# A change to a kernel

A Trainium2 kernel in Tile. Each change is traced through the code before it is run; then its result is given, and at the end why.

## The inputs

From the reference program:

~~~python
D_MODEL = 1024
BATCH = 1
SEQ = 1024
DEPTH = 1
DEC_BATCH = 1
DEC_SEQ = 64
PAST_LEN = 128
CHUNK = 64
PLE_DIM = 256
W_A = D_MODEL
N_BLOCKS_A = 16
BLOCK_A = W_A // N_BLOCKS_A
CONV_W = 4
LRU_C = 8.0
N_HEADS_B = 16
HEAD_DIM = 64
W_B = N_HEADS_B * HEAD_DIM
Q_BLOCK = 128
N_BRANCH = 2
D_IN_TOTAL = 2 * W_A + 4 * W_B + N_HEADS_B + N_BRANCH * D_MODEL
EPS = 1e-6
kernel_name = "hawk_fox_parallel_stream_step"
_drawn_inputs = setup_inputs
def setup_inputs(seed: int = 0) -> dict:
    key = jax.random.key(seed)
    ks = jax.random.split(key, 32)
    f32 = jnp.float32
    nrm = lambda k, shape, s=1.0: (jax.random.normal(k, shape, f32) * s)
    u_a = jax.random.uniform(ks[20], (DEPTH, W_A), f32, minval=0.9, maxval=0.999)
    a0 = u_a ** (1.0 / LRU_C)
    return {
        "x_prompt": nrm(ks[0], (BATCH, SEQ, D_MODEL)),
        "x_sample": nrm(ks[1], (DEC_BATCH, DEC_SEQ, D_MODEL)),
        "p_prompt": nrm(ks[2], (DEPTH, BATCH, SEQ, PLE_DIM)),
        "p_sample": nrm(ks[3], (DEPTH, DEC_BATCH, DEC_SEQ, PLE_DIM)),
        "cache_k": nrm(ks[4], (DEPTH, DEC_BATCH, PAST_LEN, N_HEADS_B, HEAD_DIM)),
        "cache_v": nrm(ks[5], (DEPTH, DEC_BATCH, PAST_LEN, N_HEADS_B, HEAD_DIM)),
        "cache_logf": jax.nn.log_sigmoid(3.0 + nrm(ks[6], (DEPTH, DEC_BATCH, PAST_LEN, N_HEADS_B))),
        "state_h": nrm(ks[7], (DEPTH, DEC_BATCH, W_A), 0.5),
        "state_conv": nrm(ks[8], (DEPTH, DEC_BATCH, CONV_W - 1, W_A)),
        "w_in": nrm(ks[9], (DEPTH, D_MODEL, D_IN_TOTAL), D_MODEL ** -0.5),
        "conv_w": nrm(ks[10], (DEPTH, CONV_W, W_A), 0.5),
        "conv_b": nrm(ks[11], (DEPTH, W_A), 0.01),
        "w_rg_a": nrm(ks[12], (DEPTH, N_BLOCKS_A, BLOCK_A, BLOCK_A), BLOCK_A ** -0.5),
        "b_rg_a": nrm(ks[13], (DEPTH, W_A), 0.01),
        "w_rg_x": nrm(ks[14], (DEPTH, N_BLOCKS_A, BLOCK_A, BLOCK_A), BLOCK_A ** -0.5),
        "b_rg_x": nrm(ks[15], (DEPTH, W_A), 0.01),
        "a_param": jnp.log(a0) - jnp.log1p(-a0),
        "b_f": 3.0 + nrm(ks[16], (DEPTH, N_HEADS_B), 0.5),
        "w_branch": nrm(ks[17], (DEPTH, N_BRANCH, W_A, D_MODEL), W_A ** -0.5),
        "w_o": nrm(ks[18], (DEPTH, D_MODEL, D_MODEL), D_MODEL ** -0.5),
        "g_pre": 1.0 + nrm(ks[19], (DEPTH, D_MODEL), 0.01),
        "g_post": 1.0 + nrm(ks[21], (DEPTH, D_MODEL), 0.01),
        "w_ple_gate": nrm(ks[22], (DEPTH, D_MODEL, D_MODEL), D_MODEL ** -0.5),
        "w_ple_proj": nrm(ks[23], (DEPTH, PLE_DIM, D_MODEL), PLE_DIM ** -0.5),
        "g_ple": 1.0 + nrm(ks[24], (DEPTH, D_MODEL), 0.01),
    }
def setup_inputs(seed=0):
    import zlib
    import numpy as np
    out = dict(_drawn_inputs(seed))
    spreads = {}
    factors = {'cache_logf': 14.419,
     'b_rg_a': 46.096,
     'b_rg_x': 42.548,
     'g_pre': 5.664,
     'g_post': 42.057,
     'g_ple': 64.0,
     'state_conv': 2.946,
     'conv_b': 5.969}
    for name, (base, spread) in spreads.items():
        noise = np.random.default_rng([zlib.crc32(name.encode()), seed]).standard_normal(out[name].shape)
        drawn = base * np.exp(spread * noise) if base else spread * noise
        out[name] = __import__('jax').numpy.asarray(drawn.astype(out[name].dtype))
    for name, factor in factors.items():
        out[name] = (out[name] * factor).astype(out[name].dtype)
    return out
~~~

## The kernel

This version passes the check below. Parts that the changes do not touch are left out, as marked.

~~~python
import heapq
from collections import deque
from contextlib import nullcontext
import concourse.bass as bass
import concourse.tile as tile
from concourse import mybir
F32 = mybir.dt.float32
F32R = mybir.dt.float32r
AF = mybir.ActivationFunctionType
ALU = mybir.AluOpType
AX = mybir.AxisListType
P = 128
D = 1024
KT = D // P
SEQ = 1024
DEC = 64
T = SEQ + DEC
NBLK = SEQ // P
PAST = 128
NH = 16
HD = 64
NP = NH // 2
PLE = 256
EPS = 1e-6
NEG = -1e30
C_XA, C_GA, C_Q, C_K, C_V, C_GB, C_FL, C_MA, C_MB = (
    0, 1024, 2048, 3072, 4096, 5120, 6144, 6160, 7184)
CH = [(0, 364), (364, 364), (728, 360)]
VCH = [(0, 346), (346, 346), (692, 348)]
HT = T // 2
CW = HT // 2
PLAIN = 2
MORE = 3
W_SC = 1092
GC = 364
HOP_PE, HOP = 250.0, 90.0
D_MAX, D_INV, D_LO, D_Y, D_YS = (240.0, 1.035), 160.0, (130.0, 1.1), 420.0, 230.0
A_EXP, A_HI, A_LO, A_ST, A_W = (450.0, 0.85), (150.0, 0.88), 380.0, 470.0, 1060.0
G_NORM = (260.0, 0.84)
G_DMA = 860.0
D_W = 1240.0
def MARGIN(ahead_by):
    return min(max(600.0 - 60.0 * ahead_by, -300.0), 600.0)
AHEAD = 4000
WAKE = 36
GA_EARLY = (1, 3, 5)
LN1P = [1.0 / 15, 1.0 / 13, 1.0 / 11, 1.0 / 9, 1.0 / 7, 1.0 / 5, 1.0 / 3]
class Pool:
    def __init__(self, tc, **kw):
        self.guard = tc.tile_pool(**kw)
        self.pool = self.guard.__enter__()
    def tile(self, *a, **kw):
        return self.pool.tile(*a, **kw)
    def close(self):
        self.guard.__exit__(None, None, None)
def hybrid_step(tc, a, o):
    nc = tc.nc
    PSUM = bass.MemoryType.PSUM
    act, dve, pool, pe, sp = nc.scalar, nc.vector, nc.gpsimd, nc.tensor, nc.sync
    def sb(name, bufs=1, side=None):
        kw = {"side": side} if side else {}
        return Pool(tc, name=name, bufs=bufs, reuse_waits="tile", **kw)
    def ps(name, bufs=1):
        return Pool(tc, name=name, bufs=bufs, space=PSUM, reuse_waits="tile")
    def f(ap):
        return ap.bitcast(F32)
    def copy_act(out, in_, scale=1.0):
        return act.activation(out=out, in_=in_, func=AF.Copy, scale=scale)
    def sub(eng, out, in0, in1):
        return eng.tensor_tensor(out=out, in0=in0, in1=in1, op=ALU.subtract)
    dram = Pool(tc, name="dram", bufs=1, space=bass.MemoryType.DRAM)
    d_rows = dram.tile([NH, 6, SEQ], F32, name="d_rows")
    d_cs = dram.tile([NH, 2, PAST + DEC], F32, name="d_cs")
    d_cq = dram.tile([2, NH, DEC], F32, name="d_cq")
    d_ma = dram.tile([KT, P, T], F32, name="d_ma")
    d_mb = dram.tile([KT, P, T], F32, name="d_mb")
    d_y = dram.tile([NP, P, T], F32, name="d_y")
    d_gb = dram.tile([KT, P, T], F32, name="d_gb")
    d_ga = dram.tile([KT, P, T], F32, name="d_ga")
    d_x = [dram.tile([P, T], F32, name=f"d_x{k}") for k in range(2)]
    d_mix = dram.tile([KT, P, T], F32, name="d_mix")
    d_q = dram.tile([2, NP, P, T], F32, name="d_q")
    d_k = dram.tile([2, NP, P, T], F32, name="d_k")
    d_b12 = dram.tile([2, P, 4, HT], F32, name="d_b12")
    NW = D // 2
    d_w = dram.tile([4, P, 4 * NW], F32, name="d_w")
    def copy_weights(n):
        i, j = n // 2, n % 2
        tc.keep_in_program_order(sp.dma_start(
            d_w[n].rearrange("p (k n) -> p k n", k=4),
            a["w_o"][i * NW:(i + 1) * NW, j * NW:(j + 1) * NW].rearrange("(k p) n -> p k n", p=P)))
    cst = sb("cst")
    warm = cst.tile([P, 1], F32, name="warm")
    dve.memset(warm[:, :], 1.0)
    act.activation(out=warm[:, :], in_=warm[:, :], func=AF.Sqrt)
    ident = cst.tile([P, P], F32, name="ident")
    pool.memset(ident[:, :], 1.0)
    pool.affine_select(out=ident[:, :], in_=ident[:, :], compare_op=ALU.is_equal, fill=0.0,
                       base=0, pattern=[[-1, P]], channel_multiplier=1)
    mask_s = cst.tile([P, PAST + DEC], F32, name="mask_s")
    pool.memset(mask_s[:, :], 0.0)
    for j in range(2):
        m = mask_s[j * HD:(j + 1) * HD, PAST:]
        pool.affine_select(out=m, in_=m, compare_op=ALU.is_ge, fill=NEG,
                           base=0, pattern=[[-1, DEC]], channel_multiplier=1)
    ones = cst.tile([P, P], F32, name="ones")
    pool.memset(ones[:, :], 1.0)
    vt = cst.tile([P, 96], F32, name="vt")
    sp4 = cst.tile([P, KT], F32, name="sp4")
    nsp8 = cst.tile([P, KT], F32, name="nsp8")
    fin = cst.tile([P, 8, KT], F32, name="fin")
    small = sb("small", bufs=2)
    def tiny(n, name, w=1, tag=None):
        return small.tile([P, w], F32, name=name, tag=tag or name)[:n, :]
    def rstd_of(ss, out, scale, tmp=None, rest=None):
        n = ss.shape[0]
        v, y, t = tmp or [tiny(n, f"r_{c}") for c in "vyt"]
        if rest is None:
            dve.tensor_scalar(out=v, in0=ss, scalar1=scale, scalar2=EPS, op0=ALU.mult, op1=ALU.add)
        else:
            dve.scalar_tensor_tensor(out=v, in0=ss, scalar=scale, in1=rest, op0=ALU.mult, op1=ALU.add)
        act.activation(out=y, in_=v, func=AF.Sqrt)
        dve.reciprocal(out=y, in_=y)
# ... lines 124 to 127 left out
    def half_log1p_exp_neg_abs(pl, x, w, name):
# ... lines 129 to 132 left out
        dve.reciprocal(out=s, in_=s)
# ... lines 134 to 449 left out
    at = 0
# ... lines 451 to 635 left out
    def running_sums():
# ... lines 637 to 656 left out
        pe.matmul(tot_p, ones[:, :P], lf2[:, :nb], start=True, stop=True)
        pe.matmul(cs_p, tri[:, :], lp[:, :], start=True, stop=True)
        pe.matmul(cs_p2[:DEC, :], ones[:, :DEC], lp[:, :], start=True, stop=False)
# ... lines 660 to 672 left out
        for j in (2, 3):
            pool.tensor_copy(cr[:, j, :], ones[:NH, :P])
# ... lines 675 to 882 left out
    booked = {"A": [], "D": [], "G": []}
# ... lines 884 to 887 left out
    def book(engine, at, ns, do=None):
        busy = booked[engine]
        while busy and busy[0][1] < now[0] - 20000.0:
            busy.pop(0)
        i = 0
        while i < len(busy) and busy[i][0] < at + ns:
            at = max(at, busy[i][1])
            i += 1
        busy.insert(i, (at, at + ns))
        if do is not None:
            serial[0] += 1
            heapq.heappush(agenda, (at, serial[0], do))
        return at + ns + HOP
# ... lines 901 to 923 left out
    def book_split():
        if ahead and ahead[0][2] is None:
# ... lines 926 to 933 left out
                look_ahead()
            at = book("A", now[0] + 5000.0, A_W, lambda: copy_act(wh[:, :, :], raw))
            book("D", at, D_W, low)
    def filler():
        left = deque()
        nxt = first_fill
        while True:
            if nxt is None:
                look_ahead()
                if not ahead or ahead[0][0][0] != "r":
                    return
                nxt = ahead.popleft()[:3:2]
            (_, dst), w = nxt
            nxt = None
            book_split()
            def evac(c, t0, n, z, dst=dst):
                late = n_halves[0] == 4
                s = wpool.tile([P, GC], F32, name="st")
                def do():
                    if late:
                        copy_act(s[:, :n], z)
                    else:
                        spill(dst, t0, n, z, s)
                    left.popleft()
                at = book("A", now[0] + 497.0 + HOP_PE, A_ST, do)
                left.append(at)
                if late:
                    book("G", at, G_DMA, lambda: pool.dma_start(dst[:, t0:t0 + n], s[:, :n]))
            for _ in panel_steps(mm, *w, xs, evac):
                spent(497.0)
                if len(left) > 1:
                    catch_up(left[0])
                yield True
    def load_v(p, i, tag="v_raw"):
        raw = p2.tile([P, SEQ if tag == "pb" else SEQ // 2], F32, name=tag, tag=tag, bufs=4 if tag == "pb" else 1)
        raw = raw[:, :SEQ // 2].rearrange("q (b d) -> q b d", d=P)
        b = slice(4 * i, 4 * i + 4)
        sp.dma_start(raw, o["v_prompt"][i * SEQ // 2:(i + 1) * SEQ // 2, p * P:(p + 1) * P].rearrange(
            "(b q) d -> q b d", q=P))
        for j in range(2):
            if i == 0:
                heads_v[2 * p + j] = p2.tile([P, NBLK, 2, HD], F32R, name="vv", tag="vv", bufs=3)
            vv = heads_v[2 * p + j]
            src = raw[:, :, j * HD:(j + 1) * HD]
            at = now[0] + (8000.0 if p else 20000.0) + 3000.0 * j
            at = book("G", at, 360.0, lambda vv=vv, src=src: pool.tensor_copy(vv[:, b, 0, :], src))
            def low(vv=vv, src=src):
                sub(pool, vv[:, b, 1, :], src, f(vv[:, b, 0, :]))
                n_halves[0] += p == 0
            book("G", at, 740.0, low)
    n_halves = [0]
    heads_v = {}
    smp = {}
    smp_at = {}
    def load_sample(p):
        cols = slice(p * P, (p + 1) * P)
        t = {n: p2.tile(s, F32, name=n, tag=n, bufs=1) for n, s in (("kc", [P, P]),)}
        sp.dma_start(t["kc"][:, :], a["cache_k"][:, cols])
        sp.dma_start(v_smp[:, 0, :], a["cache_v"][:, cols])
        sp.dma_start(v_smp[:DEC, 1, :], o["v_sample"][:, cols])
        sp.dma_start(f(cs_k[2:6, :]), d_cs[2 * p:2 * p + 2].rearrange("h s t -> (h s) t"))
        sp.dma_start(f(cs_q[:2, :]).rearrange("s (h t) -> s h t", h=2), d_cq[:, 2 * p:2 * p + 2, :])
        t["ks"] = [p2.tile([P, LS], F32R, name=f"ks{i}", tag=f"ks{i}", bufs=1) for i in "hl"]
        for i in range(2):
            sp.dma_start(f(t["ks"][i][:, PAST:]), d_k[i, p][:, SEQ:])
            for j in range(2):
                js = slice(j * HD, (j + 1) * HD)
                sp.dma_start(f(qs[i][js, js]), d_q[i, p][js, SEQ:])
        smp[p] = t
        smp_at[p] = now[0] + (12000.0 if p else 24000.0)
        vs = t["vs"] = p2.tile([P, 2, 2, P], F32R, name="vs", tag="vs", bufs=1)
        at = book("G", smp_at[p], 490.0, lambda: pool.tensor_copy(vs[:, :, 0, :], v_smp[:, :, :]))
        t["vs_at"] = book("G", at, 740.0, lambda: sub(pool, vs[:, :, 1, :], v_smp[:, :, :], f(vs[:, :, 0, :])))
    def tiny2(name):
        return p2.tile([P, 1], F32, name=name, tag=name, bufs=12 if name == "nm" else 8)[:, :]
    def lowest(s, w, out, m, least=-NEG):
        nm = tiny2("nm")
        return nm, book("D", now[0] + HOP_PE, per(D_MAX, w), lambda: dve.tensor_tensor_reduce(
            out=out, in0=s[:, :w], in1=m, scale=-1.0, scalar=least, op0=ALU.add, op1=ALU.min, accum_out=nm))
    def softmax(at, nm, n, pr):
# ... lines 1014 to 1020 stand in the diff
        n = 256 * q2 + (par + 1) * P
        return n, n // 2 if q2 >= 2 else n
    nm_first = {}
    def scores(x, i, pr):
        h, q2 = units[x]
        t = heads[h]
        half, par = divmod(i, 2)
        n, w = width(q2, par)
        q0 = (2 * q2 + par) * P
        c = slice(half * w, (half + 1) * w)
        s = p2s.tile([P, 512], F32, name="s", tag="s")
        pe.matmul(s[:, :w], t["q1"][:, q0:q0 + P], t["k1"][:, c], start=True, stop=False)
        pe.matmul(s[:, :w], t["q2"][:HD + 4, q0:q0 + P], t["k2"][:HD + 4, c], start=False, stop=True)
        spent(logits_ns(w))
        nm, at = lowest(s, w, pr[:, c], mask[:, SEQ - n + c.start:SEQ - n + c.stop],
                        nm_first.pop((x, par)) if half else -NEG)
        if c.stop < n:
            nm_first[x, par] = nm
            return at, at
        return at, softmax(at, nm, n, pr)
    turned, turned_by = {}, {}
    n_diag = [0]
    def turn_ns(n):
        return 110.0 * n - 85.0
    def logits_ns(w):
        return max(w / 2.4 + 17, 60) + max(w / 2.4 + 17, 111)
    def turn(u, g, q2, pr):
        tp = p2t.tile([P, 512], F32, name="tp2", tag="tp2")
        last = g == q2
        blocks = [(2 * g + j, par) for j in range(2) for par in range(2)]
        if last:
            blocks = [(2 * g + 1, 1), (2 * g, 0), (2 * g, 1)]
            th, tl = diag[n_diag[0] % 3]
            n_diag[0] += 1
        else:
            th = p2.tile([P, 512], F32R, name="th", tag="th", bufs=3)
            tl = p2.tile([P, 512], F32R, name="tl", tag="tl", bufs=3)
        n = P * len(blocks)
        for i, (kb, par) in enumerate(blocks):
            pe.transpose(tp[:, i * P:(i + 1) * P], pr[par][:, kb * P:(kb + 1) * P], ident[:, :])
        spent(turn_ns(len(blocks)))
        turned[u, g] = (th, tl)
        def high():
            turned_by[u, g] = copy_act(th[:, :n], tp[:, :n])
        at = book("A", now[0] + HOP_PE, per(A_HI, n), high)
        return book("D", at, per(D_LO, n), lambda: sub(dve, tl[:, :n], tp[:, :n], f(th[:, :n])))
    pvs = {}
    lo_free = [0.0]
    def values(u, g, h, q2):
        vv = heads_v[h]
        if g == 0:
            pvs[u] = pv_half()
        pv = pvs[u]
        th, tl = turned.pop((u, g))
        high = turned_by.pop((u, g))
        def part(j, x, **kw):
            v = vv[:, 2 * g + j, :, :].rearrange("p s d -> p (s d)")
            if g < q2:
                return pe.matmul(pv[:, :256], v, x[:, j * 256:(j + 1) * 256], **kw)
            c0 = P if j else 0
            return pe.matmul(pv[:, c0:256], v, x[:, :P] if j else x[:, P:3 * P], **kw)
        def high_part(j, stop=False):
            tc.declare_no_dep(part(j, th, start=False, stop=stop).ins, high.ins, reason="ordered through the low part")
        if g < q2:
            for j in range(2):
                part(j, tl, start=(g == 0 and j == 0), stop=False)
                high_part(j)
            spent(480.0)
            return
        if q2 == 0:
            part(0, tl, start=True, stop=False)
            part(1, tl, start=False, stop=False)
            high_part(1)
        else:
            part(1, tl, start=False, stop=False)
            high_part(1)
            part(0, tl, start=False, stop=False)
        high_part(0, True)
        spent(460.0)
        lo = p2.tile([HD, 256], F32, name="lo", tag="lo", bufs=1)
        y = p2.tile([HD, 256], F32, name="y", tag="y", bufs=3)
        dst = d_y[h // 2][(h % 2) * HD:(h % 2 + 1) * HD, q2 * 256:(q2 + 1) * 256]
        at = book("A", max(now[0] + HOP_PE, lo_free[0]), A_LO, lambda: copy_act(lo[:, :], pv[HD:, :256]))
        at = book("D", at, D_Y, lambda: dve.tensor_tensor(out=y[:, :], in0=pv[:HD, :256], in1=lo[:, :], op=ALU.add))
# ... lines 1105 to 1107 left out
        book("G", at, G_DMA, lambda: pool.dma_start(dst, y[:, :]))
    def sample_keys(p):
# ... lines 1110 to 1114 left out
        at = book("A", now[0] + HOP_PE, per(A_HI, P), lambda: copy_act(kh, tp[:, :P]))
        return book("D", at, per(D_LO, P), lambda: sub(dve, kl, tp[:, :P], f(kh)))
# ... lines 1117 to 1122 left out
        nm, at = lowest(s, LS, prs_s[:, :LS], mask_s[:, :])
        return at, softmax(at, nm, LS, prs_s)
    def sample_turn(p):
# ... lines 1126 to 1132 left out
        at = book("A", now[0] + HOP_PE, per(A_HI, 2 * P), lambda: copy_act(pt[:, :, 0, :], src))
        return book("D", at, per(D_LO, 2 * P), lambda: sub(dve, pt[:, :, 1, :], src, f(pt[:, :, 0, :])))
    def sample_values(p):
# ... lines 1136 to 1144 left out
        for j in range(2):
            js, ks = slice(j * HD, (j + 1) * HD), slice(P + j * HD, P + (j + 1) * HD)
            ats.append(book("A", now[0] + HOP_PE, per(A_HI, HD), lambda js=js, ks=ks: copy_act(ys[js, :], pv[js, ks])))
        for j, at in enumerate(ats):
            js = slice(j * HD, (j + 1) * HD)
            at = book("D", at, D_YS, lambda js=js: dve.tensor_tensor(out=ys[js, :], in0=pv[js, js], in1=ys[js, :],
                                                                     op=ALU.add))
        book("D", at, 0.0, lambda: sp.dma_start(d_y[p][:, SEQ:], ys[:, :]))
# ... lines 1153 to 1158 left out
    for u, (h, q2) in enumerate(units):
        p = h // 2
        if u % UP == 0:
            t_q.append(("sk", p, 0))
        if u % 2 == 0:
            s_q.extend(("s", u + i, par + 2 * half) for par in range(2) for i in range(2)
                       for half in range(1 + (units[u + i][1] >= 2)))
        t_q.extend(("t", u, g) for g in range(q2 + 1))
        v_q.extend(("v", u, g) for g in range(q2 + 1))
        if u % UP == 1:
            s_q.append(("ss", p, 0))
        if u % UP == 2:
            t_q.append(("st", p, 0))
            v_q.append(("sv", p, 0))
    done = set()
    due = {}
    s_free = deque([0.0, 0.0, 0.0])
    t_free = deque([0.0, 0.0])
    v_free = deque([0.0, 0.0])
    prs = {}
    seen = {"t": 0, "v": 0}
    last_t = {u: ("t", u, q2) for u, (h, q2) in enumerate(units)}
    def ready(step):
        kind, x, i = step
        if kind == "s":
            h, q2 = units[x]
            if h not in head_at or (x >= 4 and last_t[x - 4] not in done):
                return None
            return max(head_at[h], s_free[0])
        if kind == "ss":
            return max(due[("sk", x, 0)], s_free[0]) if ("sk", x, 0) in done else None
        if kind == "sk":
            return max(smp_at[x], t_free[0]) if x in smp_at else None
        if kind == "t":
            last = [("s", x, par + 2 * (units[x][1] >= 2)) for par in range(2)]
            if last[1] not in done or seen["t"] - seen["v"] >= 3:
                return None
            return max(due[last[0]], due[last[1]], t_free[0])
        if kind == "st":
            return max(due[("ss", x, 0)], t_free[0]) if ("ss", x, 0) in done else None
        if kind == "v":
            if ("t", x, i) not in done:
                return None
            return max(due[("t", x, i)], v_free[0] if i == 0 else 0.0)
        return max(due[("st", x, 0)], smp[x]["vs_at"], v_free[0]) if ("st", x, 0) in done else None
    def go(step):
        kind, x, i = step
        if kind == "s":
            h, q2 = units[x]
            big = q2 >= 2
            tag = "pb" if big else "pm"
            if i < 2:
                prs.setdefault(x, []).append(
                    p2.tile([P, 1024 if big else 512], F32, name=tag, tag=tag, bufs=4))
            free, due[step] = scores(x, i, prs[x][i % 2])
            s_free.popleft()
            s_free.append(free)
            if x == 1 and i == 0:
                load_head(1)
            elif x % 4 == 3 and i == (3 if big else 1):
                load_head(h + 2)
        elif kind == "ss":
            s_free.popleft()
            free, due[step] = sample_scores(x)
            s_free.append(free)
        elif kind == "v":
            values(x, i, *units[x])
            seen["v"] += 1
            if i == units[x][1] and x % UP in (3, 5) and x // UP + 1 < NP:
                load_v(x // UP + 1, x % UP // 4)
        elif kind == "sv":
            sample_values(x)
            if x + 1 < NP:
                load_sample(x + 1)
        else:
            t_free.popleft()
            if kind == "t":
                due[step] = turn(x, i, units[x][1], prs[x])
                seen["t"] += 1
            else:
                due[step] = (sample_keys if kind == "sk" else sample_turn)(x)
            t_free.append(due[step])
        done.add(step)
    booking = tc.manual_schedule(engines={act.engine, dve.engine, pool.engine})
    booking.__enter__()
    load_head(0)
    load_v(0, 0)
    load_v(0, 1, "pb")
    load_sample(0)
    def own_time(step):
        kind, x, i = step
        if kind == "s":
            return logits_ns(width(units[x][1], i % 2)[1])
        if kind == "t":
            return turn_ns(3 if i == units[x][1] else 4)
        if kind == "v":
            return 460.0 if i == units[x][1] else 480.0
        return {"sk": 109.0, "ss": 440.0, "st": 218.0, "sv": 458.0}[kind]
    fill = filler()
    own_total = sum(own_time(step) for q in (s_q, t_q, v_q) for step in q)
    own = 0.0
    filled = 0
    n_fill = 3 * KT * (1 + sum(e[0][0] == "r" for e in ahead) + sum(len(g[1]) for g in gates))
    head_start = n_fill
    while s_q or t_q or v_q:
        catch_up()
        times = [(i, ready(q[0])) for i, q in enumerate((s_q, t_q, v_q)) if q]
        times = [(i, at) for i, at in times if at is not None]
        ahead_by = filled - head_start - (n_fill - head_start) * own / own_total
        best = next((i for i, at in times if at + MARGIN(ahead_by) <= now[0]), None)
        if best is None:
            at, first_ = min((at, i) for i, at in times) if times else (now[0] + 1e9, None)
            if next(fill, False):
                filled += 1
                continue
            best = first_
            now[0] = max(now[0], at)
            catch_up()
        step = (s_q, t_q, v_q)[best].popleft()
        own += own_time(step)
        if step == ("v", 0, 0):
            head_start = filled - n_fill * own / own_total
        go(step)
    while next(fill, False):
        catch_up()
    catch_up(float("inf"))
    booking.__exit__(None, None, None)
    p2v.close()
    p2t.close()
    p2s.close()
    p2.close()
    mm.close()
    mm = ps("mm8", bufs=8)
    ypool = sb("ypool", side="right")
    ya = [tuple(ypool.tile([P, T], F32R, name=f"ya{i}{k}") for i in "hl") for k in range(5)]
    def shared(n, dt, name):
        return ypool.tile([P, T if n == "sg" else W_SC], dt, name=name, tag=f"{n}_e", bufs=1)
    lent = {n: shared(n, F32, f"{n}_e") for n in ("sg", "q", "u", "e", "x", "r")}
    p3 = sb("p3")
    early = {"g": [p3.tile([P, 2, P], F32R, name=f"g_{x}") for x in "hl"], "u": p3.tile([P, W_SC], F32, name="u"),
             "uh": p3.tile([P, W_SC], F32R, name="uh"), "ul": p3.tile([P, W_SC], F32R, name="ul", tag="ul"),
             "sg": p3.tile([P, T], F32, name="sg")}
    xps, us, gws, sig, eq, states, silus, outs = {}, {}, {}, {}, {}, {}, {}, {}
    def cv(v, k):
        return vt[:, v + k:v + k + 1]
    lent_k = (1, 3, 5, 7)
    def room(name, k):
        if k in lent_k:
            return lent[name][:, :]
        if name in early:
            return early.pop(name)[:, :]
        return p3.tile([P, T if name == "sg" else W_SC], F32, name=name)[:, :]
    ready_x = []
    def recur_in(k):
        if k < 2:
            xp = p3.tile([P, W_SC + 3], F32, name="xp")
            sp.dma_start(xp[:, 3:SEQ + 3], d_x[k][:, :SEQ])
            ready_x.append(sp.dma_start(xp[:, SEQ + 6:SEQ + 6 + DEC], d_x[k][:, SEQ:T]))
            pool.memset(xp[:, 0:3], 0.0)
            pool.memset(xp[:, W_SC + 2:W_SC + 3], 0.0)
        raw = wpool.tile([P, GC], F32, name="st")[:, :2 * P].rearrange("p (i n) -> p i n", i=2)
        gh, gl = early.pop("g") if k == 0 else [p3.tile([P, 2, P], F32R, name=f"g_{x}") for x in "hl"]
        pool.memset(raw[:, :, :], 0.0)
        for i, name in enumerate(("w_rg_a", "w_rg_x")):
            for j in range(2):
                js = slice(j * HD, (j + 1) * HD)
# ... lines 1325 to 1392 left out
    def set_sigmoid():
        act.activation(out=warm[:, :], in_=warm[:, :], func=AF.Sigmoid)
# ... lines 1395 to 1898 left out
    for at, (q, i) in enumerate(steps6):
# ... lines 1900 to 2079 left out
~~~

## The check

Each version is built for the chip and then run in the instruction-level simulator with its race detector on. The run must end, and the outputs must be finite and agree with the reference within bounds. A version can fail by a data race, a semaphore race, a deadlock, NaN or inf, wrong values, a read of memory that it has not written, or a refusal by the build. The simulator fills memory that was never written with NaN and refuses most reads of bytes that still belong to an earlier tile. Tile gives a tile its slot at its first write; tiles of one tag take their slots in the order in which the code first writes them, while other ready work may be reordered; a deadlock over slots is found when the kernel is built.

## Change 1, to the kernel above

~~~diff
--- before.py
+++ after.py
@@ -1014,7 +1014,7 @@
         sm = tiny2("sm")
         at = book("A", at, per(A_EXP, n), lambda: act.activation(
             out=pr[:, :n], in_=pr[:, :n], func=AF.Exp, scale=-1.0, bias=nm, accum_out=sm))
-        at = book("D", at, D_INV, lambda: dve.reciprocal(out=sm, in_=sm))
+        at = book("D", at, D_INV, lambda: pool.tensor_tensor(out=sm, in0=ones[:, :1], in1=sm, op=ALU.divide))
         return book("G", at, per(G_NORM, n), lambda: pool.tensor_scalar(
             out=pr[:, :n], in0=pr[:, :n], scalar1=sm, scalar2=1.0, op0=ALU.mult, op1=ALU.mult))
     def width(q2, par):
~~~

### Trace

1. The diff has one hunk, in `softmax`. The callback that inverts the row sum changes from `dve.reciprocal(out=sm, in_=sm)` to `pool.tensor_tensor(out=sm, in0=ones[:, :1], in1=sm, op=ALU.divide)`. Its booking stays on lane `"D"` with `D_INV`. It touches `sm` (tag `sm`, [128,1], 8 slots), newly reads `ones` (pool `cst`, [128,128]), and moves one instruction from the VectorE queue to the GpSimd queue. No PSUM tile, tag, shape or index changes.

2. Operands. `ones = cst.tile([P, P], F32, name="ones")` gives `ones[:, :1]` the shape [128,1]. `tiny2` returns `p2.tile([P, 1], F32, ...)[:, :]`, also [128,1]. Output and both inputs are fp32, start at partition 0 and agree in shape. Does any of them lie in PSUM, which GpSimd may not touch? `cst` and `p2` are opened with `sb(...)`, so all are SBUF. That question closes on those two constructors.

3. Who writes `ones`? `pool.memset(ones[:, :], 1.0)` fills every column long before `booking.__enter__()`. Is the name rebound or the pool closed first? The printed uses, `ones[:, :P]`, `ones[:, :DEC]` and `ones[:NH, :P]`, keep it as this tile. `p2v`, `p2t`, `p2s`, `p2` and `mm` are closed right after the loop, and `catch_up(float("inf"))` runs every callback before those closes. A read of unwritten bytes is not found.

4. Value. For n=128, the exp ACTIVATE writes `pr[:, :n]` and adds the row into `sm` through `accum_out=sm`. The divide forms 1/sm with in0 as numerator. Are the operands reversed? `in0` is `ones`, `in1` is the sum, and subtraction in `sub` uses in0 minus in1, so the same operand order yields the reciprocal. With `bias=nm` and `scale=-1.0`, the exponent is the difference from the row maximum, so the largest term is about 1 and sm is at least about 1. At n=1024 the sum is at most about 1024. Zero division and overflow do not arise. The following `tensor_scalar` multiplies by that value, as before.

5. In-place access. Element i of the output reads only element i of `sm`, with one element per partition. No later element reads an overwritten one.

6. Callback order. `softmax` books exp at `at`, the inversion no earlier than exp plus duration plus `HOP`, and normalization no earlier than the inversion plus its duration plus `HOP`. `heapq.heappush(agenda, (at, serial[0], do))` orders them by start time. The first unit, a middle one and the sample's n=LS call all use this chain. The divide is therefore traced after its producer and before its consumer.

7. Could the consumer read a stale scalar on GpSimd? The Trainium skill's GPSIMD page says that core k serves partitions 16k to 16k+15, and that consecutive instructions are no barrier between cores. Both the divide and the normalization use all 128 partitions with the same mapping, so each core reads its own results. Tile also traces the write and read of `sm` and places its waits; `manual_schedule` names engines to order, and no `declare_no_dep` is printed on `sm`. The ACT-to-GpSimd edge is likewise traced.

8. Slots. `sm` is still first written by exp, in the same callback position, so the sequence of first writes over eight slots is unchanged. On reuse, the ninth exp must wait until one of the eight earlier `sm` tiles is released by its normalization, which was already a GpSimd reader. The new accessor precedes it on that queue. No slot needs a later instruction for its release.

9. Deadlock. Lane D does not account for real GpSimd time, so a `load_v` copy or output DMA may sit behind the divide. Can its wait for ACT form a cycle? The exp callback is emitted earlier; exp needs `nm` and `pr` from an earlier VectorE callback. The normalization waited for the same exp already. The agenda is an emission order consistent with all these edges, so the mistaken cost estimate costs time only.

10. Removed VectorE work. Did something rely on VectorE reaching the reciprocal? The printed removed dependency is `high_part`: matmul of `th` is ordered through `tl`, whose `sub(dve, ... f(th[:, :n]))` reads `th`. That chain is untouched. PE transposes read `pr`, whose last writer remains the GpSimd normalization. Lines 1105 to 1107 and other omitted parts may hold further declarations; nothing printed ties one to this reciprocal.

11. Legality of the op. `ALU.divide` on GpSimd `tensor_tensor` in fp32 appears in no printed line, and the Trainium skill does not say which ALU ops that form accepts. It does say this engine runs `TENSOR_TENSOR` in software on the Q7 cores in fp32. Refusal stays a possibility without a line that establishes it.

12. Weighing: races, slots, initialization and values close. The riskiest new access is the GpSimd read of `sm` after ACT's accumulation; it closes on `accum_out=sm` being emitted first and traced as an ordinary write. The remaining risk is a build refusal of divide. The forecast is a pass.

Verdict before the run: it passes the check (chance of passing: 77 in 100).

### Result

The version was refused by the build.

~~~text
AssertionError: tensor_tensor on nc.gpsimd: divide with in0 dt.float32, in1 dt.float32 and out dt.float32 has no Pool-engine datapath: with a floating-point out the Pool engine runs only pow, or add, subtract and mult on floating-point inputs (neuron-cc: NCC_IBIR766 "the Pool engine only supports pow/add/subtract/mult for float TensorTensor", or NCC_IXCG966 / NCC_IXCG083 when in0 is a 32- or 64-bit integer); use nc.vector.tensor_tensor
  line 2077, in kernel: hybrid_step(tc, ins, outs)
  line 1264, in hybrid_step: catch_up()
  line 904, in catch_up: heapq.heappop(agenda)[2]()
  line 1017, in <lambda>: at = book("D", at, D_INV, lambda: pool.tensor_tensor(out=sm, in0=ones[:, :1], in1=sm, op=ALU.divide))
~~~

## Trying a fix

The message refuses `tensor_tensor` on `nc.gpsimd` with `divide` and float32 in0, in1 and out: for a floating-point output the Pool engine has only `pow`, or add, subtract and mult. The changed line of `softmax`, line 1017, asks for `op=ALU.divide` on `ones[:, :1]` and `sm`; it is built when `catch_up` pops its callback. Step 11 named this refusal only as a possibility. The repair has to form 1/sm with an allowed operation and leave it on GpSimd, so the message's own advice of `nc.vector` would undo the change. `pow` with `sm` as base and -1 as exponent does that. No printed constant tile holds -1, so one column is added to `cst` and filled once, beside `ones`. No other printed Pool `tensor_tensor` divides; the Pool calls of `sub` subtract.

~~~diff
--- before.py
+++ after.py
@@ -106,4 +106,6 @@
     ones = cst.tile([P, P], F32, name="ones")
     pool.memset(ones[:, :], 1.0)
+    minus_one = cst.tile([P, 1], F32, name="minus_one")
+    pool.memset(minus_one[:, :], -1.0)
     vt = cst.tile([P, 96], F32, name="vt")
     sp4 = cst.tile([P, KT], F32, name="sp4")
@@ -1015,5 +1017,5 @@
         at = book("A", at, per(A_EXP, n), lambda: act.activation(
             out=pr[:, :n], in_=pr[:, :n], func=AF.Exp, scale=-1.0, bias=nm, accum_out=sm))
-        at = book("D", at, D_INV, lambda: pool.tensor_tensor(out=sm, in0=ones[:, :1], in1=sm, op=ALU.divide))
+        at = book("D", at, D_INV, lambda: pool.tensor_tensor(out=sm, in0=sm, in1=minus_one[:, :], op=ALU.pow))
         return book("G", at, per(G_NORM, n), lambda: pool.tensor_scalar(
             out=pr[:, :n], in0=pr[:, :n], scalar1=sm, scalar2=1.0, op0=ALU.mult, op1=ALU.mult))
~~~

The message lists `pow` among the float operations of this form, and a sum of at least about 1 raised to -1 is its reciprocal. The exponent column is written before every callback and never rewritten. It takes 4 bytes per partition plus padding in `cst`, which could overflow only if a left-out phase fills SBUF almost exactly. A second fault hidden by the refusal, in ordering or in the simulator's power, is the other risk; both look small. Chance of passing: 82 in 100.

The patched version was refused by the build.

~~~text
ValueError: Not enough space for pool "p2" with 110.125 kb per partition, max_allocated=0 in MemoryType.SB. There was 110.09375 kb per partition left
  Pool allocated at kernel.py:51
  line 2079, in kernel: hybrid_step(tc, ins, outs)
  line 2047, in hybrid_step: cst.close()
  line 55, in close: self.guard.__exit__(None, None, None)
~~~

### A second try, on top of the first

The run no longer shows the refusal of `divide`, so that cause stands; the first patch fell short on space. Pool `p2` asks for 110.125 kb per partition and 110.09375 kb are left, a gap of 0.03125 kb, or 32 bytes. That is the padded size of the one-column tile `minus_one` that the patch added to `cst`, so the kernel had no 32 bytes to give. The repair needs room for one fp32 column without a further allocation. `warm` is a [128,1] fp32 tile in the same pool: 4 bytes inside a 32-byte slot. Two columns, 8 bytes, fit the same slot. The name `warm` then stands for the first column, so each `warm[:, :]`, the Sqrt and Sigmoid calls included, still touches only that column; `minus_one` is the second. Cutting a slot from a tag of `p2` would also free 32 bytes but tighten slot reuse.

~~~diff
--- before.py
+++ after.py
@@ -91,5 +91,6 @@
             a["w_o"][i * NW:(i + 1) * NW, j * NW:(j + 1) * NW].rearrange("(k p) n -> p k n", p=P)))
     cst = sb("cst")
-    warm = cst.tile([P, 1], F32, name="warm")
+    warm2 = cst.tile([P, 2], F32, name="warm")
+    warm, minus_one = warm2[:, 0:1], warm2[:, 1:2]
     dve.memset(warm[:, :], 1.0)
     act.activation(out=warm[:, :], in_=warm[:, :], func=AF.Sqrt)
@@ -106,5 +107,4 @@
     ones = cst.tile([P, P], F32, name="ones")
     pool.memset(ones[:, :], 1.0)
-    minus_one = cst.tile([P, 1], F32, name="minus_one")
     pool.memset(minus_one[:, :], -1.0)
     vt = cst.tile([P, 96], F32, name="vt")
~~~

Padded to 32 bytes, the two-column tile takes what `warm` took alone, so `p2` should again find its former room. Slicing a view once more already works in `raw[:, :, :]`. The columns share no byte; at worst Tile adds a wait between their writers. A left-out use of `warm` that needs a tile and not a view would fail the build, and the `pow` still has to run correctly in the simulator. Chance of passing: 86 in 100.

The patched version passed the check.

The run confirms that the build takes `pow` here and that two columns fit where `warm` stood; the patched version was not run on a chip. The patch cures the fault for the check and keeps the inversion on GpSimd, with no wait added by hand. It gives up no part of the change. The callback is still booked on lane `"D"` with `D_INV`, although GpSimd runs it; moving that booking to `"G"` would put it on the lane of the engine that does the work, and `D_INV` would still be the duration booked for VectorE.

## Why change 1 failed

The rule that decides the case comes from the build's message: a floating-point result limits which operations Pool `tensor_tensor` has, and division is outside that set. Before the change the inversion was `dve.reciprocal(out=sm, in_=sm)`, a VectorE instruction, so the rule did not reach it.

The first patch met a second rule: the pools open together share a fixed space per partition, and each tile takes whole 32-byte units. Beside `p2` no such unit was free, so the second patch put the new constant in padding already paid for.

On a chip. The build refuses this version, so no program exists and nothing reaches a chip.

The trace in hindsight. Step 11 reached the deciding place and left it open: "Refusal stays a possibility without a line that establishes it." Step 12 then forecast a pass, so an unsupported pair of engine and operation was treated as probably legal. Step 2 had checked memory, dtype, shape and start partition, and not the operation itself.

The printed code gave a warning, though not the rule. The only operation it sends to Pool `tensor_tensor` is the subtract inside `sub`, and its printed Pool `tensor_scalar` uses mult. The printed reciprocals are `dve.reciprocal`. That the engine works through software in fp32, which step 11 adds, shows nothing about divide.

Steps 4, 6 and 8 hold: the sum lies between about 1 and 1024, the callbacks are emitted in the order exp, inversion, normalization, and no slot of `sm` gains a later release. The divide itself never ran. The patched version kept the same chain with another operation, and it passed.

To carry over. When an elementwise instruction moves from VectorE to the Pool engine, check the pair of operation and dtype as well as memory and shape: with a floating-point output, Pool `tensor_tensor` takes pow, or add, subtract and mult on floating-point inputs, and not divide. If the replacement needs a new constant, count its padded size against the fullest phase of SBUF.
